# A change to a kernel

A Trainium2 kernel in raw Bass. Each change is traced through the code before it is run; then its result is given, and at the end why.

## The inputs

From the reference program:

~~~python
D_MODEL = 1024
BATCH = 1
SEQ = 256
DEPTH = 1
SSM_EXPAND = 2
SSM_D_INNER = SSM_EXPAND * D_MODEL
SSM_HEAD_DIM = 64
SSM_HEADS = SSM_D_INNER // SSM_HEAD_DIM
SSM_GROUPS = 4
SSM_HPG = SSM_HEADS // SSM_GROUPS
SSM_STATE = 128
SSM_CONV = 4
SSM_CHUNK = 128
SSM_CONV_DIM = SSM_D_INNER + 2 * SSM_GROUPS * SSM_STATE
NSA_HEADS = 16
NSA_HEAD_DIM = 64
NSA_WIDTH = NSA_HEADS * NSA_HEAD_DIM
NSA_KV_GROUPS = 2
NSA_HPG = NSA_HEADS // NSA_KV_GROUPS
NSA_KV_WIDTH = NSA_KV_GROUPS * NSA_HEAD_DIM
CMP_BLOCK = 32
CMP_STRIDE = 16
CMP_HIDDEN = 256
SEL_BLOCK = 64
SEL_TOPK = 4
WINDOW = 512
NSA_QBLOCK = 64
ROPE_THETA = 10000.0
MOE_GROUPS = 4
EXPERTS_PER_GROUP = 8
N_EXPERTS = MOE_GROUPS * EXPERTS_PER_GROUP
EXPERT_TOPK = 2
EXPERT_HIDDEN = 256
NORM_EPS = 1e-6
IN_SIZES = (SSM_D_INNER, SSM_CONV_DIM, SSM_HEADS, NSA_WIDTH, NSA_KV_WIDTH, NSA_KV_WIDTH, NSA_KV_WIDTH, NSA_KV_WIDTH, NSA_KV_WIDTH, NSA_KV_WIDTH, 3 * NSA_HEADS, D_MODEL, D_MODEL)
DEPTH_2 = 2
GRID_W = 64
def setup_inputs(seed=0):
    out = dict(first_inputs(seed))
    for name, value in second_inputs(seed + 1).items():
        if name != "x":
            out[name + "_2"] = value
    return out
def setup_inputs(seed=0):
    import zlib
    import numpy as np
    out = dict(_drawn_inputs(seed))
    spreads = {}
    factors = {'cmp_pe_k': 8.0,
     'cmp_pe_v': 8.0,
     'b_router_group': 5.32,
     'b_router_expert': 4.677,
     'norm1_g_2': 8.0,
     'norm2_g_2': 6.491,
     'ffn_conv_b_2': 7.038,
     'gqa_q_norm_g_2': 8.0,
     'gqa_k_norm_g_2': 8.0,
     'mla_q_norm_g_2': 8.0,
     'mla_kv_norm_g_2': 8.0,
     'final_norm_g_2': 2.785}
    for name, (base, spread) in spreads.items():
        noise = np.random.default_rng([zlib.crc32(name.encode()), seed]).standard_normal(out[name].shape)
        drawn = base * np.exp(spread * noise) if base else spread * noise
        out[name] = jnp.asarray(drawn.astype(out[name].dtype))
    for name, factor in factors.items():
        out[name] = (out[name] * factor).astype(out[name].dtype)
    return out
~~~

## The kernel

This version passes the check below. Parts that the changes do not touch are left out, as marked.

~~~python
import math
from contextlib import ExitStack
import numpy as np
import concourse.bass as bass
from concourse import mybir
F32 = mybir.dt.float32
I32 = mybir.dt.int32
ACT = mybir.ActivationFunctionType
ALU = mybir.AluOpType
AX = mybir.AxisListType
ds = bass.ds
P = 128
# ... lines 13 to 19 left out
GRP, HPG, HD, ST, CONV = 4, 8, 64, 128, 4
HEADS = GRP * HPG
DIN = HEADS * HD
CONV_DIM = DIN + 2 * GRP * ST
NH, NKV, DH = 16, 2, 64
CMP, STRIDE, HID = 32, 16, 256
NCMP = (T - CMP) // STRIDE + 1
NG, EPG, FH = 4, 8, 256
NE = NG * EPG
TOPK = 2
NPOS = TOPK * T
PT = NPOS // P
CAP = 64
OVER = (NPOS - 1) // CAP
ITEMS = NE + OVER
KVG = 4
QL, KVL, RD, ND = 384, 256, 32, 64
QK = ND + RD
FFN = 2816
FB = FFN // P
_sizes = (DIN, CONV_DIM, HEADS, NH * DH) + (NKV * DH,) * 6 + (3 * NH, D, D)
O_Z, O_XBC, O_DT, O_Q, O_KC, O_VC, O_KS, O_VS, O_KW, O_VW, O_GN, O_GS, O_GA = (
    sum(_sizes[:i]) for i in range(len(_sizes)))
SLOTW = 4096
NSLOT = 6
CONSTS = [("ident", P), ("ones", P), ("tri", P), ("trix", P), ("mneg", P), ("halves", P), ("pnsa", P),
          ("pgqa", P), ("dup0", P), ("dup1", P), ("pmla", QK), ("invf", 1), ("eps", 1), ("eps64", 1),
          ("gcos", T), ("gsin", T), ("mcos", T), ("msin", T), ("cneg", 2 * NCMP), ("c01", 2 * NCMP),
          ("rev4", NG), ("rev8", EPG), ("place", 1), ("fold", 2)]
CO, _o = {}, 0
for _n, _w in CONSTS:
    CO[_n] = (_o, _w)
    _o += _w
CW = _o
VECS = [("c", 8), ("b_ada", 48), ("norm1_g", 8), ("conv_b", 24), ("norm2_g", 8), ("final_g", 8),
        ("ssm_norm_g", 16), ("conv_w", 96), ("d_skip", 16), ("cmp_pe_k", 16), ("cmp_pe_v", 16),
        ("c_2", 8), ("c_ctx_2", 8), ("ada_b_2", 96), ("norm1_g_2", 16), ("norm2_g_2", 16),
        ("ffn_conv_b_2", 88), ("final_norm_g_2", 8), ("ffn_conv_w_2", 264), ("mla_q_norm_g_2", 3),
        ("mla_kv_norm_g_2", 2), ("gqa_q_norm_g_2", 1), ("gqa_k_norm_g_2", 1)]
VO, _o = {}, 0
for _n, _r in VECS:
    VO[_n] = _o
    _o += _r
VR = _o
VT = -(-VR // P)
STREAMS = {
    "ada": (4, 4096), "adat": (8, 4096), "z": (4, 4096), "x": (4, 4096), "bc": (4, 2048), "wso": (4, 4096), "gs": (4, 2048),
    "kv": (2, 3072), "cw1": (2, 4096), "q": (4, 2048), "nga": (4, 4096), "wo": (4, 2048),
# ... lines 68 to 73 left out
PI_BELOW = 3.1415925
NSA_QUERIES, MOE_PHASE, GQA_QUERIES, MLA_LOW_RANK, MLA_QUERIES, LAST_PHASE = 4, 8, 9, 11, 12, 14
SETUP_DMAS, REST_DMAS, LATE_DMAS = 1 + VT + 2, 3, 5
class Pair:
    def __init__(self, scores=None, values=None, tiles=(), branches=1, w=0, gate=None, output=None):
        self.scores, self.values, self.tiles = scores, values, tiles
        self.branches, self.w, self.gate, self.output = branches, w, gate, output
def pack(w, *cols):
    w = np.concatenate([w[:, a:b] for a, b in cols], axis=1) if cols else w
    k, n = w.shape
    return w.reshape(k // P, P, n).transpose(1, 0, 2).reshape(P, -1)
def constants():
    c = np.zeros((P, CW), np.float32)
    def put(name, a):
        o, w = CO[name]
        c[:a.shape[0], o:o + w] = a
    i, j = np.arange(P)[:, None], np.arange(P)[None, :]
    put("ident", i == j)
    put("ones", np.ones((P, P)))
    put("tri", i <= j)
    put("trix", i < j)
    put("mneg", np.where(i <= j, 0.0, NEG))
    put("halves", i // 64 == j // 64)
    def rot(n, quarter):
        m = np.zeros((n, n))
        for o in range(n):
            b = o // quarter
            src, sign = (o + quarter, -1.0) if b % 2 == 0 else (o - quarter, 1.0)
            m[src, o] = sign
        return m
    put("pnsa", rot(P, 32))
    put("pgqa", rot(P, 16))
    m = np.zeros((QK, QK))
    m[ND:, ND:] = rot(RD, RD // 4)
    put("pmla", m)
    put("dup0", i == j % 64)
    put("dup1", i == 64 + j % 64)
    f = np.float32(10000.0) ** (-np.arange(0, DH, 2, dtype=np.float32) / np.float32(DH))
    put("invf", f[np.arange(P) % 32][:, None])
    put("eps", np.full((P, 1), EPS))
    put("eps64", np.full((P, 1), 64 * EPS))
    def axial(dim):
        t = np.arange(T)
        half = dim // 2
# ... lines 118 to 123 left out
    put("gcos", np.concatenate([gc, gc]))
    put("gsin", np.concatenate([gs, gs]))
    mc, ms = axial(RD)
    put("mcos", np.concatenate([np.ones((ND, T)), mc]))
    put("msin", np.concatenate([np.zeros((ND, T)), ms]))
    t = np.arange(P)[:, None, None] + P * np.arange(2)[None, :, None]
    ok = STRIDE * np.arange(NCMP)[None, None, :] + CMP - 1 <= t
    put("c01", ok.reshape(P, -1))
    put("cneg", np.where(ok, 0.0, NEG).reshape(P, -1))
    put("place", i)
    put("fold", i % 32 == np.arange(2)[None, :])
    put("rev4", np.broadcast_to(NG - np.arange(NG), (P, NG)))
    put("rev8", np.broadcast_to(EPG - np.arange(EPG), (P, EPG)))
    return c
def build(nc, dr):
    with ExitStack() as ctx:
# ... lines 140 to 143 left out
        banks = ctx.enter_context(nc.psum_tensor("bank", [P, 8, 512], F32))
        bank = [banks[:, i, :] for i in range(8)]
# ... lines 146 to 163 left out
        def C(name, rows=P):
            o, w = CO[name]
            return consts[0:rows, o:o + w]
# ... lines 167 to 180 left out
                self.at += n
                assert self.at <= self.buf.shape[1]
                if len(shape) == 2:
                    ap = ap.rearrange("p (a b) -> p a b", a=shape[0])
                if len(shape) == 3:
                    ap = ap.rearrange("p (a b c) -> p a b c", a=shape[0], b=shape[1])
                return ap
        ident, ones = C("ident"), C("ones")
        setup_landed = sem("setup_landed")
        rest_landed = sem("rest_landed")
        late_landed = sem("late_landed")
        slot_landed = [sem(f"slot{i}_landed") for i in range(NSLOT)]
        slot_free = [sem(f"slot{i}_free") for i in range(NSLOT)]
        gqa_landed = [sem(f"gqa{i}_landed") for i in range(KVG)]
        gu_landed = [sem(f"gate_up{i}_landed") for i in range(4)]
        dn_landed = [sem(f"down{i}_landed") for i in range(4)]
        phase = sem("phase_ended")
        names = """
            vec_turned vec_ready csil_zeroed csil_ready rows_ready ada_mm ada_rows ada_cols ada_ready
            sq_ready ss_ready std_ready hn_scaled hn_ready rope_reduced rope_sin
            dt_pe dt_dve dt_act group_done gsm_ready
            ssm_z ssm_zs ssm_x ssm_acc ssm_taps ssm_skip ssm_conv ssm_tok ssm_bcb ssm_xw ssm_E ssm_Ex ssm_state ssm_stT ssm_seg
            ssm_exp ssm_M ssm_yd ssm_yoff ssm_yo ssm_y ssm_sq ssm_ss ssm_std
            out_mm out_sig out_ev gemm_mm gemm_ev
            kv_mm kv_raw kv_rot kv_roped kv_dup kv_ready gates_ready hid_mm hid_silu cmp_mm cmp_ready
            q_mm q_raw q_rot q_roped q_sq q_ss q_std q_normed v_mm v_ready
            cs_mm cs_max cs_exp cs_ready ct_mm ct_ev
            att_S att_max att_exp att_scaled att_T att_PT att_O att_ev
            route_pe route_dve route_act tok_mm tok_ev
            moe_iota moe_zeroed moe_G moe_X moe_Xev moe_rows moe_rows_ev moe_xt moe_h moe_silu moe_he moe_hT moe_hTev
            moe_y moe_yev moe_S moe_sum
            ffn_mm ffn_acc ffn_taps ffn_silu ffn_ev up_T up_S up_p up_copied up_added stored""".split()
        s = {n: sem(n) for n in names}
        def counts():
            return dict.fromkeys(names, 0)
        spare = ring[:, 4 * SLOTW:6 * SLOTW]
        row_buf = spare[:, 2 * SLOTW - 3 * 512:].rearrange("p (a n) -> p a n", a=3)
        pl = Place(arena)
        vec_rows = pl(VT, P)
        pos_i, pos_f, ang, turns, tmp_rope = pl(T), pl(T), pl(T), pl(T), pl(T)
        pl = Place(arena)
        gates = pl(2, 3 * NH)
        ncos8, nsin8 = pl(T), pl(T)
        merged = pl(KD, T)
        after_merged = pl.at
        dt_in, dt_a, dt_b, dt_c, dt_d = (pl(2, HEADS) for _ in range(5))
        ssm_small = pl(4 * 2, HEADS)
        gsm = pl(4 * 2, HPG)
        a_neg = pl(HEADS)
        ynorm = pl(DIN // P, T)
        zs = pl(4, T)
        conv = pl(6, T)
        xdt = pl(2, 512)
        w_small = xdt.rearrange("p a b -> p (a b)")[:, 0:KD * (HEADS + 3 * NH)].rearrange("p (k n) -> p k n", k=KD)
        c_row = ynorm[:, 12:16, :].rearrange("p a t -> p (a t)")
        yssm = pl(4, T)
        pl = Place(spare)
        xw, bcb, state_t, e_bc, yoff = pl(512), pl(3 * P), pl(512), pl(512), pl(4, P)
        b_tok, cb = bcb[:, 0:P], bcb[:, P:3 * P].rearrange("p (c t) -> p c t", c=2)
        acc = pl(6, T)
        mexp = pl(2, 512)
        ysq = pl(4 * T)
        rs_ssm = pl(T)
        dt_wide = pl(512)
        pl = Place(arena, 10752)
        out_sig = pl(4, T)
        out_tmp = pl(2, T)
        pl = Place(arena, after_merged)
        ct = pl(4, 8 * P)
        pl = Place(arena, after_merged)
        k_raw, k_roped, k_tmp = pl(3, T), pl(3, T), pl(3, T)
        vc_raw = pl(T)
        blk = [pl(16, 2 * NCMP) for _ in range(2)]
        hid = pl(4, 2 * NCMP)
        pl = Place(arena, after_merged + 4 * 8 * P)
        v_tok = pl(2, 2, P)
        kk = [pl(2, T) for _ in range(NKV)]
        k_cmp = pl(2 * NCMP)
        v_cmp = pl(2, DH)
        o_t = pl(KD, T)
        gsel = pl(4, 3 * 8)
        cs, cs_m, cs_s = pl(4, 2 * NCMP), pl(8), pl(8)
        assert pl.at <= 10752
        pl = Place(spare)
        q_raw, q_t, q_tmp = pl(2, T), pl(2, T), pl(2, T)
        pl = Place(spare, 4200)
        q_all = pl(KD, T)
        pl = Place(spare)
# ... lines 269 to 272 left out
        pl = Place(arena)
# ... lines 274 to 278 left out
        pl = Place(spare)
# ... lines 280 to 287 left out
        firsts, after, limit, spread = pl(2), pl(1), pl(1), pl(1)
# ... lines 289 to 301 left out
        pl = Place(arena)
# ... lines 303 to 308 left out
        pl = Place(arena)
        gq_sq, gq_std = pl(3, 512), pl(3, 512)
        pl = Place(arena, KD * T)
# ... lines 312 to 315 left out
        pl = Place(ring[:, SLOTW:2 * SLOTW])
        mva = pl(4, 2 * KD * ND)
        pl = Place(spare, 4200)
# ... lines 319 to 321 left out
        pl = Place(spare)
# ... lines 323 to 326 left out
        pl = Place(spare)
# ... lines 328 to 338 left out
        def mla_keys(rows, trip, q, hh):
            return mka[q][rows, ds(trip * 2 + hh, 1), :].rearrange("p a t -> p (a t)")
        nth = {}
        OUT_BANK = (0, 4, 2, 3)
        def since(i, first):
            return not isinstance(i, int) or i >= first
        def upto(i, end):
            return not isinstance(i, int) or i < end
        def projected(g, x):
            return bank[6 + x % 2 if x < 2 or since(g, 1) else 3]
# ... lines 349 to 483 left out
        def _(pe):
# ... lines 485 to 514 left out
            def ada_cols(out, c, buf, ncol):
                pe.wait_ge(s["ada_rows"], c + 1)
                for x in range(4):
                    last = mm(out[:, 2 * x:2 * x + ncol], row_buf[:, buf, x * P:(x + 1) * P], C("fold")[:, 0:ncol],
                              start=True, stop=True)
                last.then_inc(s["ada_cols"], 1)
            def sums(w):
                for k in range(KD):
                    pe.wait_ge(s["sq_ready"], n["sq_ready"] + k + 1)
                    last = mm(bank[7][:, 0:w], ones, hn[:, k, 0:w], start=k == 0, stop=k == KD - 1)
# ... lines 525 to 571 left out
            def attention(pairs, per, done, outs):
                N = len(pairs)
                for p in range(N + 3):
# ... lines 575 to 579 left out
                    if 2 <= p < N + 2:
# ... lines 581 to 584 left out
                        for e in range(2):
                            for x, c in enumerate(pairs[t].tiles):
                                last = tr(bank[4 + e][:, x * P:(x + 1) * P], probs[t % 3][:, e, c:c + P], ident)
# ... lines 588 to 592 left out
                        if v % per == 0 and g >= 2:
                            pe.wait_ge(s["att_ev"], outs + g - 1)
                        pairs[v].values(bank[6 + g % 2], probs_t[v % 2]).then_inc(s["att_O"], 1)
                pe.wait_ge(s["att_ev"], outs + N // per)
            pe.wait_ge(setup_landed, 16 * SETUP_DMAS)
            for v in range(VT):
                r = min(P, VR - v * P)
                last = tr(bank[v][:, 0:r], vec_rows[0:r, v, :], ident[0:r, 0:r])
            last.then_inc(s["vec_turned"], 1)
            pe.wait_ge(s["csil_ready"], 1)
            norm(T)
            for q in range(4):
                ada_rows(q, q, 1)
                if q >= 1:
                    ada_cols(bank[4][:, (q - 1) * 8:q * 8], q - 1, (q - 1) % 3, 1)
            ada_cols(bank[4][:, 24:32], 3, 0, 1)
            taken(1, 0, 1, 2, 3)
            pe.wait_ge(rest_landed, 16 * REST_DMAS)
            def hx(k):
                return hn[:, k, 0:T]
            xt = [conv[:, b, :] for b in range(4)]
            b_t, c_tt = conv[:, 4, :], conv[:, 5, :]
            dtag = [gsm[:, c, :] for c in range(2)]
            def project(b, sl, width, first):
                for x in range(2):
                    last = dot(bank[b][:, x * T:(x + 1) * T],
                               lambda k: slot(sl)[:, k * width + (first + x) * P:k * width + (first + x + 1) * P], hx, KD)
                return last
            def project_x(g, x):
                if x == 0:
                    landed(1, g)
                project(6 + x, 1, 512, 2 * x).then_inc(s["ssm_x"], 1)
                if x == 1:
                    free(1)
            def project_bc(g):
                landed(2, g)
                if since(g, 1):
                    pe.wait_ge(s["ssm_taps"], g * 3 + 1)
                project(6 if since(g, 1) else 3, 2, T, 0).then_inc(s["ssm_x"], 1)
                free(2)
            def project_z(g, b0, b1):
                landed(0, g)
                if since(g, 1):
                    pe.wait_ge(s["ssm_taps"], g * 3 + 2)
                project(b0, 0, 512, 0).then_inc(s["ssm_z"], 1)
                if since(g, 1):
                    pe.wait_ge(s["ssm_taps"], g * 3 + 3)
                project(b1, 0, 512, 2).then_inc(s["ssm_z"], 1)
                free(0)
            def squares():
                dot(bank[7][:, 0:T], lambda b: ones, lambda b: ysq[:, b * T:(b + 1) * T], 4).then_inc(s["ssm_ss"], 1)
            def group(g, last_group):
                pe.wait_ge(s["ssm_conv"], g + 1)
                for c in range(2):
                    for b in range(4):
                        tr(bank[c][:, b * P:(b + 1) * P], xt[b][:, c * P:(c + 1) * P], ident)
                tr(bank[2][:, 0:P], b_t[:, 0:P], ident)
                for c in range(2):
                    last = mm(bank[2][:, (1 + c) * P:(2 + c) * P], b_t[:, c * P:(c + 1) * P], c_tt[:, c * P:(c + 1) * P],
                              start=True, stop=True)
                last.then_inc(s["ssm_tok"], 1)
                pe.wait_ge(s["ssm_zs"], g + 1)
                if not last_group:
                    project_x(g + 1, 0)
                if since(g, 1):
                    pe.wait_ge(s["ssm_sq"], g)
                    squares()
                pe.wait_ge(s["gsm_ready"], g + 1)
                for pr in range(4):
                    last = mm(bank[3][:, pr * P:(pr + 1) * P], dt_wide[:, pr * P:(pr + 1) * P], C("tri"),
                              start=True, stop=True)
                last.then_inc(s["ssm_E"], 1)
                def decays(u):
# ... lines 666 to 676 stand in the diff
                    pe.wait_ge(s["ssm_M"], g * 4 + (u + 1))
                    for h in range(4):
                        head = 4 * hh + h
                        o = (h // 2) * T + c * P
                        last = mm(bank[1 + hh][64 * (h % 2):64 * (h % 2) + 64, o:o + P],
                                  xdt[:, c, head * HD:(head + 1) * HD], mexp[:, u % 2, h * P:(h + 1) * P],
                                  start=True, stop=True)
                    last.then_inc(s["ssm_yd"], 1)
                decays(0)
                decays(1)
                pe.wait_ge(s["ssm_xw"], g + 1)
                pe.wait_ge(s["ssm_bcb"], g + 1)
                mm(bank[0][:, :], b_tok, xw, start=True, stop=True).then_inc(s["ssm_state"], 1)
                if not last_group:
                    if since(g, 1):
                        pe.wait_ge(s["ssm_std"], g)
                    project_x(g + 1, 1)
                within(0)
                decays(2)
                within(1)
                decays(3)
                pe.wait_ge(s["ssm_Ex"], g + 1)
                pe.wait_ge(s["ssm_stT"], g + 1)
# ... lines 700 to 716 left out
            for c in range(2):
                mm(bank[4][:, c * HEADS:(c + 1) * HEADS], C("tri"), ssm_small[:, c, :], start=True, stop=True)
            mm(bank[4][:, 2 * HEADS:3 * HEADS], ones, ssm_small[:, 0, :], start=True, stop=True).then_inc(s["dt_pe"], 1)
# ... lines 720 to 755 left out
            mm(bank[3][:, :], C("pnsa"), k_raw[:, 0:2, :], start=True, stop=True)
            mm(bank[4][:, 0:T], C("pnsa"), k_raw[:, 2, :], start=True, stop=True).then_inc(s["kv_rot"], 1)
            pe.wait_ge(s["kv_roped"], 1)
            for g in range(NKV):
                dup = C(f"dup{g}")
# ... lines 761 to 784 left out
            def turn_cmp(j):
                pe.wait_ge(s["cs_ready"], j + 1)
                if since(j, 1):
                    pe.wait_ge(s["ct_ev"], j)
                for t in range(8):
                    last = tr(bank[4 + t // 4][0:NCMP, (t % 4) * P:(t % 4 + 1) * P],
                              cs[:, t // 2, (t % 2) * NCMP:(t % 2 + 1) * NCMP], ident)
                last.then_inc(s["ct_mm"], 1)
            def queries(j):
                landed(2, j)
                if since(j, 1):
# ... lines 796 to 800 left out
                if since(j, 1):
                    turn_cmp(j - 1)
                pe.wait_ge(s["q_raw"], j + 1)
                mm(bank[1][:, :], C("pnsa"), q_raw, start=True, stop=True).then_inc(s["q_rot"], 1)
# ... lines 805 to 818 left out
            def nsa_pair(j, u, qt):
                w = P * (qt + 1)
                def scores(*out):
# ... lines 822 to 825 left out
                    for e in range(2):
                        diag = out[e][:, 0:2 * w].rearrange("p (b k) -> p b k", b=2)[:, :, qt * P:w]
                        last = mm(diag, C("mneg"), ident.unsqueeze(1).to_broadcast([P, 2, P]), start=False, stop=True)
# ... lines 829 to 854 left out
            for t in range(TT):
                for k in range(KD):
                    last = tr(bank[2 + 2 * t + k // 4][:, (k % 4) * P:(k % 4 + 1) * P], hn[:, k, t * P:(t + 1) * P], ident)
            last.then_inc(s["tok_mm"], 1)
            pe.wait_ge(s["route_dve"], 3)
            mm(bank[1][:, 0:NE], C("trix"), selm[:, 0, :], start=True, stop=True)
            mm(bank[1][:, NE:2 * NE], C("trix"), selm[:, 1, :], start=True, stop=False)
            mm(bank[1][:, NE:2 * NE], ones, selm[:, 0, :], start=False, stop=True)
            dot(bank[1][0:NE, 2 * NE:2 * NE + 1], lambda t: selm[:, t, :], lambda t: ones[:, 0:1], TT).then_inc(s["route_pe"], 1)
            pe.wait_ge(s["route_dve"], 4)
            mm(bank[0][:, 0:NE], cnt[0:NE, 0:1].to_broadcast([NE, P]), C("trix", NE)[:, 0:NE], start=True, stop=True)
            mm(bank[0][0:NE, NE:NE + 2], C("trix", NE)[:, 0:NE], cnt[0:NE, :], start=True, stop=True).then_inc(s["route_pe"], 1)
# ... lines 867 to 874 left out
            def token_rows():
                for b, pair in ((6, (pos_a, pos_b)), (7, (t2b, t2c))):
                    for x, value in enumerate(pair):
                        for t in range(TT):
                            last = mm(bank[b][:, x * T + t * P:x * T + (t + 1) * P], value[:, t, 0:1].to_broadcast([P, P]), ident,
# ... lines 880 to 890 left out
            def step(i):
# ... lines 892 to 903 left out
                if 1 <= i < ITEMS + 1:
                    x = (i - 1) % 2
                    pe.wait_ge(s["moe_he"], i)
                    tr(bank[x][:, T:T + P], he[:, x, :], ident).then_inc(s["moe_hT"], 1)
# ... lines 908 to 927 left out
            mm(bank[5][:, 0:3 * OVER], ones[0:NE, :], table[0:NE, :], start=True, stop=True).then_inc(s["route_pe"], 1)
# ... lines 929 to 935 left out
            for l in range(2):
                norm(T2)
                if l == 0:
# ... lines 939 to 945 left out
                    def block_step(b, g):
                        c = g * 3 + b
                        if upto(g, KVG):
                            if b == 0:
                                pe.wait_ge(gqa_landed[g], 16)
                            if since(c, 3):
# ... lines 952 to 954 left out
                        if since(c, 1) and upto(c - 1, 3 * KVG):
                            pe.wait_ge(s["q_sq"], c)
                            if since(c, 2):
                                pe.wait_ge(s["q_std"], c - 1)
                            mm(bank[3][:, :], C("halves"), gq_sq[:, (b - 1) % 3, :], start=True, stop=True).then_inc(s["q_ss"], 1)
                        if since(c, 2):
                            x, xg = (b - 2) % 3, g if b == 2 else g - 1
                            pe.wait_ge(s["q_normed"], c - 1)
                            if since(c, 3):
                                pe.wait_ge(s["q_roped"], c + (4 - 2))
                            mm(bank[4][:, 0:T], C("pgqa"), gqa_block(x, xg)[:, 0:T], start=True, stop=True).then_inc(s["q_rot"], 1)
# ... lines 966 to 991 left out
                else:
# ... lines 993 to 1005 left out
                    dot(bank[0][:, 0:T], lambda b: ones, lambda b: cq_sq[:, b, :], 3)
                    dot(bank[7][:, :], lambda b: ones, lambda b: ckv_sq[:, b, :], 2).then_inc(s["kv_rot"], 1)
                    pe.wait_ge(s["kv_ready"], 2)
                    mm(bank[6][ND:QK, 0:T], C("pmla")[ND:QK, ND:QK], kr_raw[ND:QK, 0:T], start=True, stop=True) \
                        .then_inc(s["kv_dup"], 1)
                    end_phase()
                    def heads(it, q, trip):
                        if upto(it, 8):
# ... lines 1014 to 1018 left out
                            if since(it, 2):
                                pe.wait_ge(s["q_raw"], it + (4 - 1))
                            for hh in range(2):
                                dot(bank[b4][0:QK, hh * T:(hh + 1) * T], lambda k: uq[:, k, hh, :], lambda k: cqn[:, k, :], 3)
# ... lines 1023 to 1028 left out
                        if since(it, 1):
                            x = 1 - q
                            pe.wait_ge(s["q_raw"], it + 4)
                            if since(it, 3):
                                pe.wait_ge(s["q_roped"], it + (16 - 2))
                            mm(bank[4 * x + 2][0:QK, :], C("pmla", QK), mq_raw[x][0:QK], start=True, stop=True).then_inc(s["q_rot"], 1)
# ... lines 1035 to 1108 left out
        def _(act_e):
# ... lines 1110 to 1117 left out
            def sums(w, updated):
# ... lines 1119 to 1125 left out
                fn(rstd[:, 0:w], bank[7][:, 0:w], ACT.Sqrt, scale=1.0 / D, bias=C("eps")).then_inc(s["std_ready"], 1)
                norms[0] += 1
            def shifted(w, shift, layer):
                for k in range(KD):
                    act_e.wait_ge(s["hn_scaled"], n["hn_scaled"] + k + 1)
                    for part in range(w // T):
                        x = hn[:, k, part * T:(part + 1) * T]
                        last = fn(x, x, ACT.Identity, bias=ada[layer][:, shift + k, part:part + 1])
# ... lines 1134 to 1146 left out
            def attention(pairs, done):
                N = len(pairs)
                for p in range(N + 2):
                    if p < N:
# ... lines 1151 to 1154 left out
                        for e in range(2):
                            for b in range(u.branches):
                                o = b * u.w
                                last = fn(probs[p % 3][:, e, o:o + u.w], banks[:, 2 * (p % 2) + e, o:o + u.w], ACT.Exp,
                                          bias=nmax[p % 3][:, e, b:b + 1], accum_out=psum_[p % 3][:, e, b:b + 1])
                            last.then_inc(s["att_exp"], 1)
                    if p >= 2:
# ... lines 1162 to 1166 left out
                        fn(probs_t[t % 2][:, :, 0:w], banks[:, 4:6, 0:w], ACT.Copy).then_inc(s["att_PT"], 1)
            act_e.wait_ge(s["vec_turned"], 1)
            for v in range(VT):
                r = min(P, VR - v * P)
                fn(cols[:, v * P:v * P + r], bank[v][:, 0:r], ACT.Copy)
# ... lines 1172 to 1183 left out
            fn(a_neg, rows32[:, HEADS:2 * HEADS], ACT.Exp)
            act_e.wait_ge(s["dt_dve"], 1)
            fn(dt_b, dt_a, ACT.Exp).then_inc(s["dt_act"], 1)
# ... lines 1187 to 1189 left out
            fn(ssm_small[:, 6, :], ssm_small[:, 7, :], ACT.Exp).then_inc(s["dt_act"], 1)
            def newest(g, x):
                act_e.wait_ge(s["ssm_x"], g * 3 + (x + 1))
                for y in range(2):
                    j = g + (16 + 4 * y) if x == 2 else g * 4 + (2 * x + y)
                    last = fn(acc[:, 2 * x + y, :], projected(g, x)[:, y * T:(y + 1) * T], ACT.Identity,
                              scale=cols[:, ds(j + (VO["conv_w"] + 3 * 24), 1)], bias=cols[:, ds(j + VO["conv_b"], 1)])
                last.then_inc(s["ssm_acc"], 1)
            def square():
                fn(ysq, yssm, ACT.Square).then_inc(s["ssm_sq"], 1)
            def root(count):
                act_e.wait_ge(s["ssm_ss"], count)
                fn(rs_ssm, bank[7][:, 0:T], ACT.Sqrt, scale=1.0 / 512, bias=C("eps")).then_inc(s["ssm_std"], 1)
            def convolved(g):
                act_e.wait_ge(s["ssm_taps"], g * 3 + 3)
                if since(g, 1):
                    act_e.wait_ge(s["ssm_skip"], g)
                fn(conv, acc, ACT.Silu).then_inc(s["ssm_conv"], 1)
            def gate(g, b0, b1):
                if since(g, 1):
                    act_e.wait_ge(s["ssm_y"], g)
                for b, src in enumerate((b0, b1)):
                    act_e.wait_ge(s["ssm_z"], g * 2 + (b + 1))
                    last = fn(zs[:, 2 * b:2 * b + 2, :], bank[src][:, :], ACT.Silu)
                last.then_inc(s["ssm_zs"], 1)
            def group(g, last_group):
# ... lines 1216 to 1222 stand in the diff
                    root(g)
                act_e.wait_ge(s["ssm_E"], g + 1)
                fn(e_bc, bank[3][:, :], ACT.Exp).then_inc(s["ssm_Ex"], 1)
                def decay(u):
                    c, hh = u // 2, u % 2
                    act_e.wait_ge(s["ssm_seg"], g * 4 + (u + 1))
                    if u >= 2:
                        act_e.wait_ge(s["ssm_yd"], g * 4 + (u - 1))
                    for h in range(4):
                        last = fn(mexp[:, u % 2, h * P:(h + 1) * P], bank[4 + u % 2][:, h * P:(h + 1) * P], ACT.Exp,
                                  bias=gsm[:, 2 + c, 4 * hh + h:4 * hh + h + 1])
                    last.then_inc(s["ssm_exp"], 1)
                decay(0)
                decay(1)
                act_e.wait_ge(s["ssm_state"], g + 1)
                fn(state_t, bank[0][:, :], ACT.Copy).then_inc(s["ssm_stT"], 1)
                if not last_group:
                    newest(g + 1, 1)
                decay(2)
                decay(3)
                if not last_group:
                    newest(g + 1, 2)
                    convolved(g + 1)
                    gate(g + 1, 7, 6)
            for x in range(3):
                newest(0, x)
            convolved(0)
            gate(0, 5, 4)
            act_e.wait_ge(late_landed, 16 * LATE_DMAS)
            fn(c_row, c_row, ACT.Silu)
            fn(c_rows[:, :, :], c_rows[:, :, :], ACT.Silu).then_inc(s["rows_ready"], 1)
            group(0, False)
            with act_e.Fori(1, GRP - 1) as g:
# ... lines 1256 to 1264 left out
            fn(k_raw[:, 0, :], bank[0][:, 0:T], ACT.Copy)
            fn(vc_raw, bank[0][:, T:T2], ACT.Copy)
            fn(k_raw[:, 1:3, :], bank[1][:, :], ACT.Copy).then_inc(s["kv_raw"], 1)
            act_e.wait_ge(s["kv_dup"], 1)
            for g in range(NKV):
                fn(kk[g], bank[g][:, :], ACT.Copy)
# ... lines 1271 to 1273 left out
            def queries(j):
                if upto(j, 4):
                    act_e.wait_ge(s["q_mm"], j + 1)
                    fn(q_raw, bank[0][:, :], ACT.Copy).then_inc(s["q_raw"], 1)
                if since(j, 1):
                    act_e.wait_ge(s["ct_mm"], j)
                    for x in range(2):
                        last = fn(ct[0:NCMP, ds(j - 1, 1), x * 512:(x + 1) * 512].rearrange("p a q -> p (a q)"),
                                  bank[4 + x][0:NCMP, :], ACT.Copy)
                    last.then_inc(s["ct_ev"], 1)
                if upto(j, 4):
                    act_e.wait_ge(s["cs_max"], j + 1)
                    fn(cs, cs, ACT.Exp).then_inc(s["cs_exp"], 1)
# ... lines 1287 to 1298 left out
            for t in range(TT):
                for x in range(2):
                    last = fn(h_tok[:, t, x * 512:(x + 1) * 512], bank[2 + 2 * t + x][:, :], ACT.Copy)
            last.then_inc(s["tok_ev"], 1)
            act_e.wait_ge(s["route_dve"], 1)
            fn(g4b, g4a, ACT.Exp).then_inc(s["route_act"], 1)
            act_e.wait_ge(s["route_dve"], 2)
            fn(e8b, e8a, ACT.Exp).then_inc(s["route_act"], 1)
            for k in range(KD):
                act_e.wait_ge(s["moe_X"], k + 1)
                fn(xs[:, k, 0:NPOS], bank[2 + k % 4][:, :], ACT.Copy).then_inc(s["moe_Xev"], 1)
            act_e.wait_ge(s["moe_rows"], 1)
            for dst, src in ((pos_rows, bank[6]), (w_rows, bank[7])):
                fn(dst, src[:, :], ACT.Copy).then_inc(s["moe_rows_ev"], 1)
            for i in range(ITEMS + 2):
# ... lines 1314 to 1318 left out
                if i >= 2:
# ... lines 1320 to 1323 left out
                    fn(y_sb[v % 2], bank[6 + v % 2][:, :], ACT.Copy).then_inc(s["moe_yev"], 1)
            norm(T)
            end_phase()
            for l in range(2):
                norm(T2, 0, 1 + l, updated=l == 1)
                if l == 0:
                    act_e.wait_ge(s["v_mm"], 1)
                    for x in range(2):
                        last = fn(gva[:, 2 * x:2 * x + 2, :], bank[6 + x][:, :], ACT.Copy)
                    last.then_inc(s["v_ready"], 1)
                    def block_step(b, g):
# ... lines 1335 to 1338 left out
                        if since(c, 1):
                            x = (b - 1) % 3
                            act_e.wait_ge(s["q_ss"], c)
                            if x < 2:
                                last = fn(gq_std[:, x, :], bank[3][:, :], ACT.Sqrt, bias=C("eps64"))
                            else:
                                last = fn(gq_std[:, x, :], bank[3][:, :], ACT.Sqrt, scale=1.0 / DH, bias=C("eps"))
# ... lines 1346 to 1355 left out
                else:
# ... lines 1357 to 1361 left out
                    fn(kr_raw[ND:QK, :], bank[6][ND:QK, :], ACT.Copy).then_inc(s["kv_raw"], 1)
                    act_e.wait_ge(s["kv_rot"], 2)
                    fn(rstd[:, 0:T], bank[0][:, 0:T], ACT.Sqrt, scale=1.0 / QL, bias=C("eps"))
                    fn(ckv_rstd[:, :], bank[7][:, :], ACT.Sqrt, scale=1.0 / KVL, bias=C("eps")).then_inc(s["kv_roped"], 1)
                    end_phase()
                    def heads(q, trip):
                        it = trip * 2 + q
                        act_e.wait_ge(s["q_mm"], it + 17)
                        if since(it, 2):
                            act_e.wait_ge(s["q_roped"], it + 15)
                        fn(mq_raw[q][0:QK], bank[4 * q][0:QK, :], ACT.Copy)
                        for hh in range(2):
                            fn(mla_keys(slice(0, ND), trip, q, hh), bank[4 * q + 1][hh * ND:(hh + 1) * ND, :], ACT.Copy)
                        fn(mva[:, :, ds(it * P, P)], bank[4 * q + 3][:, :].rearrange("p (t d) -> p t d", t=4), ACT.Copy) \
# ... lines 1376 to 1386 left out
                cw, cb = VO["ffn_conv_w_2"] + l * 3 * 2 * FB, VO["ffn_conv_b_2"] + l * 2 * FB
# ... lines 1388 to 1391 left out
                def middle_tap(j, q, x):
                    fn(ffn_acc[:, 2 * q + x, :], up_u[q][:, x, :], ACT.Identity,
                       scale=cols[:, ds(j + (cw + 2 * FB + x * FB), 1)], bias=cols[:, ds(j + (cb + x * FB), 1)]) \
                        .then_inc(s["ffn_acc"], 1)
                def up_seven(j, q, later):
                    act_e.wait_ge(s["up_p"], j * 7 + 1)
                    act_e.wait_ge(s["up_added"], j * 7 + 5)
                    fn(up_part[q][:, 0, :], bank[4 * q][:, 0:T], ACT.Copy).then_inc(s["up_copied"], 1)
# ... lines 1400 to 1405 left out
                def up_eight(i, q):
                    j = i * 2 + q
                    act_e.wait_ge(s["ffn_ev"], j + (n["ffn_ev"] + 1))
                    for x in range(2):
                        act_e.wait_ge(s["ffn_mm"], j * 2 + (x + 1))
                        fn(ffn_acc[:, 2 * q + x, 0:w], bank[2 * q + x][:, 0:w], ACT.Identity,
                           scale=cols[:, ds(j + (cw + 2 * FB + x * FB), 1)], bias=cols[:, ds(j + (cb + x * FB), 1)]) \
# ... lines 1413 to 1431 left out
        def _(pool):
# ... lines 1433 to 1456 left out
            for q in range(2):
                copy(mka[q][rows, :, :], kr_raw[rows].unsqueeze(1).to_broadcast([RD, KD, T2]))
            pool.drain().then_inc(s["cmp_ready"], 1)
        @block.vector
        def _(ve):
# ... lines 1462 to 1476 left out
            def ada_bias(layer, src, chunks, first, ncol, bias):
                src = src.rearrange("p (n c) -> p n c", c=2)[:, :, 0:ncol]
                V.tensor_tensor(ada[layer][:, ds(first * 4, chunks * 4), 0:ncol], src,
                                cols[:, ds(first * 4 + bias, chunks * 4)].unsqueeze(2).to_broadcast([P, chunks * 4, ncol]),
                                ALU.add).then_inc(s["ada_ready"], 1)
            sums = [ada_sum[:, 8 * x:8 * x + 8].rearrange("p (n c) -> p n c", c=2) for x in range(2)]
            def ada_turned(sl, landings, layer, first, x, blocks, frees, spare_banks=None):
# ... lines 1484 to 1500 left out
                bias = VO["b_ada"] if layer == 0 else VO["ada_b_2"] + 48 * (layer - 1)
                V.tensor_tensor(ada[layer][:, ds(first + lo, m), 0:ncol], sums[x][:, lo:lo + m, 0:ncol],
                                cols[:, ds(first + (lo + bias), m)].unsqueeze(2).to_broadcast([P, m, ncol]), ALU.add)
# ... lines 1504 to 1593 left out
            V.tensor_scalar(ang, pos_f, C("invf"), None, ALU.mult)
# ... lines 1595 to 1627 left out
            bias = rows32[:, 0:HEADS].unsqueeze(1).to_broadcast([P, 2, HEADS])
            V.tensor_tensor(dt_in, bank[5][:, 0:160].rearrange("p (c n) -> p c n", c=2)[:, :, 0:HEADS], bias, ALU.add)
# ... lines 1630 to 1653 left out
            V.tensor_tensor(ssm_small[:, 0:2, :], dt, a_neg.unsqueeze(1).to_broadcast([P, 2, HEADS]), ALU.mult)
# ... lines 1655 to 1665 left out
            def taps(g, x):
                ve.wait_ge(s["ssm_acc"], g * 3 + (x + 1))
                for back in range(1, CONV):
# ... lines 1669 to 1673 left out
                    ve.drain() if back < CONV - 1 else ve.drain().then_inc(s["ssm_taps"], 1)
# ... lines 1675 to 1680 left out
                                           cols[:, ds(g * 4 + (VO["ssm_norm_g"] + b), 1)], rs_ssm, ALU.mult, ALU.mult)
                ve.drain()
            def group(g, last_group):
                V.tensor_copy(gsm, ssm_small[:, :, ds(g * HPG, HPG)])
                ve.drain()
                V.tensor_copy(dt_wide.rearrange("p (h d) -> p h d", h=HPG), gsm[:, 1, :].unsqueeze(2).to_broadcast([P, HPG, HD])) \
                    .then_inc(s["gsm_ready"], 1)
                ve.wait_ge(s["ssm_tok"], g + 1)
                for c in range(2):
                    V.tensor_tensor(xdt[:, c, :].rearrange("p (h d) -> p h d", h=HPG),
                                    bank[c][:, :].rearrange("p (h d) -> p h d", h=HPG),
                                    gsm[:, 4 + c, :].unsqueeze(2).to_broadcast([P, HPG, HD]), ALU.mult)
                ve.drain()
                V.tensor_tensor(xw.rearrange("p (h d) -> p h d", h=HPG), xdt[:, 0, :].rearrange("p (h d) -> p h d", h=HPG),
                                gsm[:, 6, :].unsqueeze(2).to_broadcast([P, HPG, HD]), ALU.mult).then_inc(s["ssm_xw"], 1)
                if not last_group:
                    taps(g + 1, 0)
                if since(g, 1):
                    normed(g - 1)
# ... lines 1700 to 1709 stand in the diff
                if not since(g, 1):
                    ve.wait_ge(s["rows_ready"], 1)
                ada_turned(3, g * 32 + 16 * nth["adat", 0], 0, g * 8 + 16, 0, range(4), True)
                if not last_group:
                    taps(g + 1, 1)
                decayed(2)
                decayed(3)
                ve.wait_ge(s["ssm_yoff"], g + 1)
                ve.wait_ge(s["ssm_Ex"], g + 1)
                V.tensor_tensor(yoff, bank[3][:, :].rearrange("p (b t) -> p b t", b=4),
                                e_bc.rearrange("p (b t) -> p b t", b=4), ALU.mult)
                if not last_group:
                    taps(g + 1, 2)
                ve.wait_ge(s["ssm_yd"], g * 4 + 4)
                for b in range(4):
                    V.scalar_tensor_tensor(yssm[:, b, :], conv[:, b, :], cols[:, ds(g * 4 + (VO["d_skip"] + b), 1)],
                                           bank[1 + b // 2][:, (b % 2) * T:(b % 2 + 1) * T], ALU.mult, ALU.add)
                ve.drain().then_inc(s["ssm_skip"], 1)
                V.tensor_tensor(yssm[:, :, P:T], yssm[:, :, P:T], yoff, ALU.add)
                ve.drain()
                ve.wait_ge(s["ssm_zs"], g + 1)
# ... lines 1731 to 1749 left out
            def over(table, m):
                return table.unsqueeze(1).to_broadcast([P, m, T])
# ... lines 1752 to 1758 left out
            for x, name in enumerate(("cmp_pe_k", "cmp_pe_v")):
                pe_cols = cols[:, VO[name]:VO[name] + 16]
                for g in range(NKV):
                    src = bank[5 + x][:, g * T:(g + 1) * T].rearrange("p (c j) -> p j c", j=STRIDE)
                    for h in range(2):
                        rows = slice(64 * h, 64 * h + 64)
                        for late in range(2):
                            V.tensor_tensor(blk[x][rows, 8 * late:8 * late + 8, g * NCMP:(g + 1) * NCMP],
                                            src[rows, h:STRIDE:2, late:late + NCMP],
                                            pe_cols[rows, 8 * late:8 * late + 8].unsqueeze(2).to_broadcast([64, 8, NCMP]), ALU.add)
# ... lines 1769 to 1783 left out
            def queries(j):
# ... lines 1785 to 1793 left out
                if since(j, 1):
                    ve.wait_ge(s["ct_mm"], j)
                for half in range(2):
                    V.tensor_tensor(cs[:, half:4:2, :], bank[2 + half][:, 0:4 * NCMP].rearrange("p (a c) -> p a c", a=2),
                                    C("cneg").unsqueeze(1).to_broadcast([P, 2, 2 * NCMP]), ALU.add)
# ... lines 1799 to 1802 left out
                V.tensor_tensor(cs8, cs8, cs_m.unsqueeze(2).to_broadcast([P, 8, NCMP]), ALU.subtract).then_inc(s["cs_max"], 1)
                ve.wait_ge(s["cs_exp"], j + 1)
                V.tensor_tensor(cs, cs, C("c01").unsqueeze(1).to_broadcast([P, 4, 2 * NCMP]), ALU.mult)
# ... lines 1806 to 1814 left out
                V.tensor_tensor(cs8, cs8, cs_s.unsqueeze(2).to_broadcast([P, 8, NCMP]), ALU.mult).then_inc(s["cs_ready"], 1)
# ... lines 1816 to 1832 left out
            def b2(x, m):
                return x.to_broadcast([P, 2, m])
            def first_max(x, rev, top, key, out, m):
# ... lines 1836 to 1839 left out
                V.tensor_tensor(key, key, rev.unsqueeze(1).to_broadcast([P, 2, m]), ALU.mult)
# ... lines 1841 to 1845 left out
            V.tensor_tensor(lg, bank[0][:, 0:72].rearrange("p (t n) -> p t n", t=2),
                            rows32[:, 3 * HEADS:].unsqueeze(1).to_broadcast([P, 2, 36]), ALU.add)
            ve.drain()
            gl, el = lg[:, :, 0:NG], lg[:, :, NG:NG + NE]
            first_max(gl, C("rev4"), t2a, g4b, g4c, NG)
            V.tensor_tensor(g4a, gl, b2(t2a, NG), ALU.subtract)
            ve.drain().then_inc(s["route_dve"], 1)
            for t in range(2):
                V.tensor_tensor(e32[:, t], el[:, t].rearrange("p (g e) -> p g e", g=NG),
                                g4c[:, t, :].unsqueeze(2).to_broadcast([P, NG, EPG]), ALU.mult)
# ... lines 1856 to 1874 left out
            first_max(e8b, C("rev8"), t2b, e8c, e8d, EPG)
            V.scalar_tensor_tensor(e8b, e8d, -2.0, e8b, ALU.mult, ALU.add)
            ve.drain()
            first_max(e8b, C("rev8"), t2c, e8c, e8e, EPG)
# ... lines 1879 to 1886 left out
            for t in range(2):
                og = g4c[:, t, :].unsqueeze(2).to_broadcast([P, NG, EPG])
                for dst, src in ((sel_a, e8d), (sel_b, e8e)):
                    V.tensor_tensor(dst[:, t, :].rearrange("p (g e) -> p g e", g=NG), og,
                                    src[:, t, :].unsqueeze(1).to_broadcast([P, NG, EPG]), ALU.mult)
# ... lines 1892 to 1909 left out
            V.tensor_tensor(pos, pos, start.unsqueeze(1).to_broadcast([P, 2, NE]), ALU.add)
# ... lines 1911 to 1940 left out
            V.tensor_scalar(table[0:NE, OVER:2 * OVER], reached[0:NE], C("place", NE), None, ALU.mult)
# ... lines 1942 to 1944 left out
            V.tensor_scalar(row64, C("place"), 64.0, -64.0, ALU.is_ge, ALU.mult)
            ve.drain()
            V.tensor_tensor(row64, row64, C("place"), ALU.add)
# ... lines 1948 to 1991 left out
            for l in range(2):
# ... lines 1993 to 1996 left out
                if l == 0:
                    def block_step(b, g):
                        c = g * 3 + b
                        if since(c, 1) and upto(c - 1, 3 * KVG):
# ... lines 2001 to 2008 left out
                        if since(c, 2):
                            x, xg = (b - 2) % 3, g if b == 2 else g - 1
                            block = gqa_block(x, xg)[:, 0:T]
                            V.tensor_tensor(gq_cos, block, C("gcos"), ALU.mult)
                            ve.wait_ge(s["q_rot"], c + (4 - 1))
                            V.tensor_tensor(gq_sin, bank[4][:, 0:T], C("gsin"), ALU.mult)
# ... lines 2015 to 2027 left out
                else:
                    V.tensor_scalar(qcos[0:QK], C("mcos", QK), QK ** -0.5, None, ALU.mult)
                    V.tensor_scalar(qsin[0:QK], C("msin", QK), QK ** -0.5, None, ALU.mult)
# ... lines 2031 to 2048 left out
                    def heads(it, q):
                        if since(it, 1):
                            x = 1 - q
                            ve.wait_ge(s["q_raw"], it + 4)
                            V.tensor_tensor(mq_t[0:QK], mq_raw[x][0:QK], qcos[0:QK].unsqueeze(1).to_broadcast([QK, 2, T]), ALU.mult)
                            ve.wait_ge(s["q_rot"], it + 16)
                            V.tensor_tensor(mq_tmp[0:QK], bank[4 * x + 2][0:QK, :].rearrange("p (a t) -> p a t", a=2),
                                            qsin[0:QK].unsqueeze(1).to_broadcast([QK, 2, T]), ALU.mult)
# ... lines 2057 to 2239 left out
~~~

## The check

Each version is built for the chip and then run in the instruction-level simulator with its race detector on. The run must end, and the outputs must be finite and agree with the reference within bounds. A version can fail by a data race, a semaphore race, a deadlock, NaN or inf, wrong values, a read of memory that it has not written, or a refusal by the build. The simulator fills memory that was never written with NaN and refuses most reads of bytes that still belong to an earlier tile.

## Change 1, to the kernel above

~~~diff
--- before.py
+++ after.py
@@ -666,11 +666,10 @@
                     c, hh = u // 2, u % 2
                     if u >= 2:
                         pe.wait_ge(s["ssm_exp"], g * 4 + (u - 1))
-                    mm(bank[4 + u % 2][:, :], ident, C("mneg").unsqueeze(1).to_broadcast([P, 4, P]), start=True, stop=False)
                     for h in range(4):
                         head = 4 * hh + h
                         last = mm(bank[4 + u % 2][:, h * P:(h + 1) * P], dtag[c][:, head:head + 1].to_broadcast([P, P]),
-                                  C("tri"), start=False, stop=h == 3)
+                                  C("tri"), start=h == 0, stop=h == 3)
                     last.then_inc(s["ssm_seg"], 1)
                 def within(u):
                     c, hh = u // 2, u % 2
@@ -1216,7 +1215,7 @@
                 if since(g, 1):
                     square()
                 act_e.wait_ge(s["ssm_tok"], g + 1)
-                fn(bcb, bank[2][:, 0:3 * P], ACT.Copy).then_inc(s["ssm_bcb"], 1)
+                fn(b_tok, bank[2][:, 0:P], ACT.Copy).then_inc(s["ssm_bcb"], 1)
                 if not last_group:
                     newest(g + 1, 0)
                 if since(g, 1):
@@ -1700,10 +1699,13 @@
                 if last_group:
                     ada_turned(1, 16 * nth["adat", 2 * GRP - 1], 0, 44, 1, range(4), True)
                 ve.wait_ge(s["ssm_bcb"], g + 1)
+                V.tensor_tensor(cb, bank[2][:, P:3 * P].rearrange("p (c t) -> p c t", c=2),
+                                C("tri").unsqueeze(1).to_broadcast([P, 2, P]), ALU.mult)
+                ve.drain()
                 def decayed(u):
                     ve.wait_ge(s["ssm_exp"], g * 4 + (u + 1))
                     m = mexp[:, u % 2, :].rearrange("p (h t) -> p h t", h=4)
-                    V.tensor_tensor(m, m, cb[:, u // 2, :].unsqueeze(1).to_broadcast([P, 4, P]), ALU.mult) \
+                    V.scalar_tensor_tensor(m, m, 1.0, cb[:, u // 2, :].unsqueeze(1).to_broadcast([P, 4, P]), ALU.min, ALU.mult) \
                         .then_inc(s["ssm_M"], 1)
                 decayed(0)
                 decayed(1)
~~~

### Trace

1. The hunks in order.
 - PE `decays`: drops the `ident` × `C("mneg")` matmul into `bank[4 + u % 2]`, and the four head matmuls now carry `start=h == 0`.
 - ACT `group`: the copy from bank 2 shrinks from 384 columns to `b_tok` (128) and still increments `ssm_bcb`.
 - DVE `group`: after `ssm_bcb` a new `tensor_tensor` writes `cb` from bank 2 columns 128:384 times `C("tri")`, followed by a drain.
 - DVE `decayed`: becomes `(m min 1.0) * cb`.

2. PSUM flags, u=0, bank 4. h=0 writes columns 0:128 with start, which clears the bits of the whole 2 KiB bank in all four quadrants. Do h=1, 2, 3 without start add to old data? The Trainium skill's PSUM page says a write without `first_mm` overwrites where the bit is clear. Columns 128:512 were cleared and each is written once, so they receive fresh values. No other matmul into bank 4 falls between them. u=1 does the same in bank 5; u=2 returns to bank 4 after `ssm_exp >= g*4+1`, and u=3 to bank 5 after `g*4+2`. For g=3 the thresholds are 13 and 14. Stale sums are ruled out.

3. Mask orientation. `mm(bank[2][:, (1+c)P...], b_t, c_tt)` gives row = source s, column = target t. `tri` is `i <= j` and the dropped `mneg` was 0 for `i <= j`, so the same triangle survives. The decay matmul gives the prefix sum at column t in every row, and ACT adds `gsm[:, 2 + c]` per row. On kept entries the exponent is a decay, at most about zero, so `min 1.0` changes only rounding on the diagonal.

4. Off-triangle entries. The exponent is now positive there and can be large at s=127, t=0. Could 0 × inf make NaN? Operation order is min first: inf becomes 1, then 1 × 0 = 0. The exponent itself is a finite difference of sums, so exp does not receive NaN. An infinity may sit in `mexp` between ACT and DVE; PE reads `mexp` only after `ssm_M`, which follows the min. The input draws for dt and A are not printed, so whether exp overflows cannot be computed. The outputs stay finite either way.

5. Who owns `cb`? ACT now writes columns 0:128 of `bcb`, DVE columns 128:384: disjoint. DVE writes `cb` before `decayed(0)`, with `ve.drain()` between, so the read is fresh. The old `cb` readers of group g-1 are DVE's own `decayed` calls, followed by drains at `ssm_skip` and after the `yoff` add. The first write in spare, g=0, sits behind `ssm_bcb >= 1`, itself after ACT's `ssm_tok` wait, the same chain that guarded the former ACT write. `b_tok` is read by PE after `ssm_bcb >= g+1`.

6. Bank 2 now has a later DVE reader. ACT's read is over at `ssm_bcb`, so the two reads do not collide. PE next writes bank 2 in `within(1)` (hh=1, `bank[1 + hh]`), after `ssm_M >= g*4+2`. Those increments come from `decayed(0)` and `decayed(1)`, both after the drained read; for g=0 the value is 2, for g=3 it is 14. `within(0)` writes bank 1. `project_x` uses 6 and 7, `ssm_E` bank 3, the state matmul bank 0. Next group's transposes into bank 2 wait on `ssm_conv >= g+2`, whose `convolved` waits `ssm_skip >= g+1`. The bank is protected on the printed paths; lines 700 to 716 are left out.

7. Last group: `ada_turned(1, ...)` runs on DVE ahead of the new read. Does that form a cycle? `decayed(0)` already stood behind it and no wait was added or removed, so each `ssm_bcb` and `ssm_M` count stays 1 and 4 per group. This closes on the counts.

8. Legality. `tensor_tensor` has one PSUM input, fp32, 2×128 columns, with `tri` broadcast to `[P, 2, P]`; both views match `cb`. The `scalar_tensor_tensor` has two SBUF inputs starting at partition 0, shape `[P, 4, P]`, exact in-place output, and an immediate scalar. DVE may read PSUM and nothing here touches GpSimd.

9. Weighing. No ordering or value fault emerged. The riskiest new access is DVE's read of bank 2, closed by `pe.wait_ge(s["ssm_M"], g * 4 + (u + 1))` before `within(1)`. The residual risk is an infinite intermediate in `mexp`, neutralised arithmetically by the min before the multiply. The forecast is a pass.

Verdict before the run: it passes the check (chance of passing: 76 in 100).

### Result

The version produced NaN or inf.

~~~text
NonfiniteError: dt.float32@bank_set+2560:[[4096, 128], [1, 128]]_acted has 431 nonfinite elements, 2.630615234375%
~~~

## Trying a fix

The message names an activation output, `_acted`, with 431 nonfinite elements. Its pattern starts at 2560 = 5 × 512: bank 5, columns 0:128, and 431 is 2.63 percent of 128 × 128. That is the input of ACT's `Exp` in `decay(u)` for odd u and h = 0. Without the `mneg` matmul, column t of row s holds the prefix at t, and the bias `gsm[:, 2 + c, ...]` leaves a positive exponent where s > t. Above about 88 the fp32 exponential is infinite, and the check stops there, before DVE's `ALU.min`. Step 4 foresaw the infinity but judged it harmless. A repair can cap the exponent at zero before `Exp`. ACT can do so in `mexp` under the existing waits, while the causal mask stays in `cb`.

~~~diff
--- before.py
+++ after.py
@@ -1229,7 +1229,10 @@
                         act_e.wait_ge(s["ssm_yd"], g * 4 + (u - 1))
                     for h in range(4):
-                        last = fn(mexp[:, u % 2, h * P:(h + 1) * P], bank[4 + u % 2][:, h * P:(h + 1) * P], ACT.Exp,
-                                  bias=gsm[:, 2 + c, 4 * hh + h:4 * hh + h + 1])
-                    last.then_inc(s["ssm_exp"], 1)
+                        fn(mexp[:, u % 2, h * P:(h + 1) * P], bank[4 + u % 2][:, h * P:(h + 1) * P], ACT.Identity,
+                           bias=gsm[:, 2 + c, 4 * hh + h:4 * hh + h + 1])
+                    act_e.drain()
+                    fn(mexp[:, u % 2, :], mexp[:, u % 2, :], ACT.Relu, scale=-1.0)
+                    act_e.drain()
+                    fn(mexp[:, u % 2, :], mexp[:, u % 2, :], ACT.Exp, scale=-1.0).then_inc(s["ssm_exp"], 1)
                 decay(0)
                 decay(1)
~~~

`Relu` of the negated sum followed by `Exp` of its negation gives exp(min(x, 0)), at most one, so no infinity arises; kept entries retain their value. The drains order the in-place passes, and `ssm_exp` still counts one per `decay` after the bank reads. No tile or semaphore is added. The remaining risks are the wrapper `fn` refusing `Relu`, the drain on ACT, and a second fault in the DVE mask that the stop hid. A pass is likelier than not. Chance of passing: 82 in 100.

The patched version passed the check.

The pass confirms that bounding the exponent before `ACT.Exp` is enough for this check; the patched version was not run on a chip. It removes the infinite intermediate that the check refused and adds no cross-engine wait. By the code's arithmetic, `ALU.min` and the zero in `cb` already turned that infinity into 0 before PE read it, so the patch leaves the masked products as they were and in effect only quiets the check. It gives up nothing of the mask's move to `cb`, but each `decay` gains two in-place ACT passes and two drains. The lines that fill `ssm_small[:, 2:4, :]`, from which `gsm[:, 2 + c]` is copied, are left out, so its sign is inferred from its use as the bias of a decay and from the overflow in the message. `ALU.min` in `decayed` is now redundant.

## Why change 1 failed

The deciding rule is the check's own: "NaN or inf" fails a version, also in the result of an intermediate activation. Before the change, the matmul with `C("mneg")` kept the masked exponents far below zero ahead of the exponential. On a chip, inf clamped to 1 and multiplied by 0 gives 0 by the code's arithmetic, so likely only the checker objects. Not run.

The trace in hindsight. Step 4 went wrong. It closed with "The outputs stay finite either way", and so assumed that only outputs are judged. The check lists "NaN or inf" as a way to fail by itself, and the run shows that this covers an intermediate activation. Step 9 repeated the slip as "neutralised arithmetically".

The step also excused itself because the input draws are not printed. The exact magnitude is indeed not printed, but two printed things pointed to overflow: the passing kernel spends a whole matmul on `mneg` before `ACT.Exp`, and the change adds `min` with 1.0, which matters beyond rounding only if exponents turn positive. A sum over up to 127 steps needs only about 0.7 per step to pass 88. The patched version bounds the exponent ahead of `Exp`, whatever the draws.

The accumulation flags, mask orientation, bank 2 ordering and counts of steps 2, 3, 5, 6 and 7 hold.

To carry over. When a mask moves from before an exponential to after it, bound the exponent in the masked region before the exponential, unless it is known to stay below overflow. A later clamp or multiply by zero does not satisfy a check that rejects nonfinite intermediates.
